# A change to a kernel

A Trainium2 kernel in raw Bass. Each change is traced through the code before it is run; then its result is given, and at the end why.

## The inputs

From the reference program:

~~~python
D_MODEL = 1024
BATCH = 1
SEQ = 512
DEPTH = 1
DEC_BATCH = 8
DEC_SEQ = 8
PAST_LEN = 4096
PAGE_SIZE = 128
N_META = 16
NORM_EPS = 1e-6
CONV_A_DIM = D_MODEL
CONV_A_W = 3
SSD_INNER = 2 * D_MODEL
SSD_HEADDIM = 64
SSD_HEADS = SSD_INNER // SSD_HEADDIM
SSD_STATE = 128
SSD_GROUPS = 4
SSD_HPG = SSD_HEADS // SSD_GROUPS
SSD_CONV_W = 4
SSD_CONV_DIM = SSD_INNER + 2 * SSD_GROUPS * SSD_STATE
SSD_CHUNK = 128
IN_DIM = 3 * CONV_A_DIM + SSD_INNER + SSD_CONV_DIM + SSD_HEADS + 2 * D_MODEL
PEER_HEADS = 8
N_KEYS = 128
N_EXPERTS = N_KEYS * N_KEYS
PEER_TOPK = 16
PEER_QDIM = 256
PEER_HALF = PEER_QDIM // 2
PEER_BLOCK = 256
kernel_name = 'hybrid_shortconv_ssd_peer_step'
_drawn_inputs = setup_inputs
def setup_inputs(seed: int = 0) -> dict:
    key = jax.random.key(seed)
    ks = jax.random.split(key, 32)
    f32 = jnp.float32
    nrm = lambda k, shape, scale: jax.random.normal(k, shape, f32) * scale
    dt_init = jnp.exp(jax.random.uniform(ks[10], (DEPTH, SSD_HEADS), f32, math.log(1e-3), math.log(1e-1)))
    return {
        'x_prompt': nrm(ks[0], (BATCH, SEQ, D_MODEL), 1.0),
        'x_sample': nrm(ks[1], (DEC_BATCH, DEC_SEQ, D_MODEL), 1.0),
        'state_conv_a': nrm(ks[2], (DEPTH, DEC_BATCH, CONV_A_W - 1, CONV_A_DIM), 1.0),
        'state_conv_ssd': nrm(ks[3], (DEPTH, DEC_BATCH, SSD_CONV_W - 1, SSD_CONV_DIM), 1.0),
        'state_ssm': nrm(ks[4], (DEPTH, DEC_BATCH, SSD_HEADS, SSD_HEADDIM, SSD_STATE), 0.1),
        'meta_tokens': nrm(ks[5], (N_META, D_MODEL), 1.0),
        'norm_mix_w': 1.0 + nrm(ks[6], (DEPTH, D_MODEL), 0.02),
        'w_in': nrm(ks[7], (DEPTH, D_MODEL, IN_DIM), D_MODEL ** -0.5),
        'conv_a_w': nrm(ks[8], (DEPTH, CONV_A_W, CONV_A_DIM), CONV_A_W ** -0.5),
        'w_a_out': nrm(ks[9], (DEPTH, CONV_A_DIM, D_MODEL), CONV_A_DIM ** -0.5),
        'ssd_conv_w': nrm(ks[11], (DEPTH, SSD_CONV_W, SSD_CONV_DIM), SSD_CONV_W ** -0.5),
        'ssd_conv_b': nrm(ks[12], (DEPTH, SSD_CONV_DIM), 0.01),
        'ssd_dt_bias': dt_init + jnp.log(-jnp.expm1(-dt_init)),
        'ssd_a_log': jnp.log(jax.random.uniform(ks[13], (DEPTH, SSD_HEADS), f32, 1.0, 16.0)),
        'ssd_d': 1.0 + nrm(ks[14], (DEPTH, SSD_HEADS), 0.1),
        'ssd_norm_w': 1.0 + nrm(ks[15], (DEPTH, SSD_INNER), 0.02),
        'w_ssd_out': nrm(ks[16], (DEPTH, SSD_INNER, D_MODEL), SSD_INNER ** -0.5),
        'w_o': nrm(ks[17], (DEPTH, D_MODEL, D_MODEL), D_MODEL ** -0.5),
        'norm_ffn_w': 1.0 + nrm(ks[18], (DEPTH, D_MODEL), 0.02),
        'peer_w_q': nrm(ks[19], (DEPTH, D_MODEL, PEER_HEADS * PEER_QDIM), D_MODEL ** -0.5),
        'peer_sub_keys': nrm(ks[20], (DEPTH, PEER_HEADS, 2, N_KEYS, PEER_HALF), PEER_HALF ** -0.5),
        'peer_u': nrm(ks[21], (DEPTH, N_EXPERTS, D_MODEL), D_MODEL ** -0.5),
        'peer_v': nrm(ks[22], (DEPTH, N_EXPERTS, D_MODEL), PEER_HEADS ** -0.5),
        'norm_final_w': 1.0 + nrm(ks[23], (D_MODEL,), 0.02),
    }
def setup_inputs(seed=0):
    import zlib
    import numpy as np
    out = dict(_drawn_inputs(seed))
    spreads = {}
    factors = {'ssd_conv_b': 3.666, 'ssd_norm_w': 8.775, 'norm_final_w': 24.361, 'norm_ffn_w': 12.853}
    for name, (base, spread) in spreads.items():
        noise = np.random.default_rng([zlib.crc32(name.encode()), seed]).standard_normal(out[name].shape)
        drawn = base * np.exp(spread * noise) if base else spread * noise
        out[name] = __import__('jax').numpy.asarray(drawn.astype(out[name].dtype))
    for name, factor in factors.items():
        out[name] = (out[name] * factor).astype(out[name].dtype)
    return out
~~~

## The kernel

This version passes the check below. Parts that the changes do not touch are left out, as marked.

~~~python
from contextlib import ExitStack
import concourse.bass as bass
from concourse import mybir
ALU = mybir.AluOpType
ACT = mybir.ActivationFunctionType
AX = mybir.AxisListType
F32 = mybir.dt.float32
F32R = mybir.dt.float32r
BF16 = mybir.dt.bfloat16
F16 = mybir.dt.float16
U32 = mybir.dt.uint32
P = 128
D = 1024
KT = D // P
N_META, SEQ = 16, 512
DEC_B, DEC_L = 8, 8
TP = N_META + SEQ
TS = DEC_B * DEC_L
T = TP + TS
HF = T // 2
HP = TP - HF
TK = T - N_META
HK = TK // 2
EPS = 1e-6
HEADS, HEADDIM, STATE = 32, 64, 128
GROUPS, HPG = 4, 8
GW = HPG * HEADDIM
XT = 2 * D // P
CT = XT + 2 * GROUPS
HA, HS = 2, 3
C0 = N_META - 2 * HA
HC = (T - C0) // 2
LA = HA + TP + DEC_B * (HA + DEC_L)
LS = HS + TP + DEC_B * (HS + DEC_L)
CHUNKS = [(0, N_META)] + [(N_META + P * c, P) for c in range(SEQ // P)] + [(TP, TS)]
NC = len(CHUNKS)
PH, NKEYS, TOPK = 8, 128, 16
HALF = P // 2
SPREAD = 2
PAIR = 4
PARTS = PH // PAIR
NX = P // SPREAD
NS = P + NX
ND = TK - NS
T_ROWS, T_HALF = TK - P, TK - P - HALF
TT = [(T_ROWS, PH), (T_HALF, PH // 2)] + [(t, PH) for t in range(0, T_HALF, P)]
DENSE = [j for j, (t, _) in enumerate(TT) if t < ND]
assert T_HALF % P == 0 and T_HALF <= ND
TB = 16
TW_ = TB // 2
NB = ND // TB
SB = 2 * TB
GI = 8
NG = NKEYS // GI
LOWEST = -3.0e38
NT = 8
NQ = T // NT
TAIL = NKEYS - GI
M_TILE = [None, -5, 7, 32, 57, 82]
UT = [0] + [b - a for a, b in zip(M_TILE[1:], M_TILE[2:])]
M_TOP = M_TILE[-1]
M_LEAD = M_TOP + 2
UB = [(b + 1) * (TAIL - 1 - M_LEAD) // NB - b * (TAIL - 1 - M_LEAD) // NB for b in range(NB)]
M_BLOCK = [M_LEAD + sum(UB[:b]) for b in range(NB + 1)]
M_GATE = M_BLOCK[-1]
HS_ = 4
UG = 7
M_FIRST = -13
UG_FIRST = [1, 0, 1, 0, 1, 0, 1, 0, 1, 0, 1, 0, 1]
assert sum(UG_FIRST) == UG
UG_ALL = 9
M_RING = M_TILE[3] + 9
PICK_LAG = 4
ROW_LAG = 3
N_PICK = PH * TOPK
N_ROW = N_PICK + N_PICK // SPREAD
DOTS_T = [0, 14, 38, 38, 38]
N_SEARCH = sum(DOTS_T)
assert N_SEARCH == N_PICK
N_BESIDE = 24
B_SPREAD = 2
DOTS_B = [0] * B_SPREAD + [(b + 1) * N_BESIDE // (NB - B_SPREAD) - b * N_BESIDE // (NB - B_SPREAD)
                           for b in range(NB - B_SPREAD)]
N_TAIL = N_PICK + N_BESIDE
DOTS_U = [8, 2, 2, 2, 2, 2, 2, 2, 2]
DOTS_V = [2, 2, 2, 2, 2, 2, 2, 2]
assert sum(DOTS_U) + sum(DOTS_V) == N_ROW - N_TAIL
I_SUM = 2 * GI
PART = float(2 ** 15)
assert M_GATE == TAIL - 1
GQ = 4
RECTS = [(0, 1, 16), (1, 4, 8), (4, 8, 4), (8, TOPK, 2)]
PLACES = [sum((b - a) * w for a, b, w in RECTS[:r]) for r in range(len(RECTS) + 1)]
N_CAND = PLACES[-1]
assert all((i + 1) * (w + 1) > TOPK for a, b, w in RECTS for i in range(a, b))
assert all(w == TOPK >> r and PLACES[r] % w == 0 for r, (a, b, w) in enumerate(RECTS))
SEARCH = 6 * 2 * PH * (NKEYS + 192) + 6 * PH * (N_CAND + 192) + 1400 + 2 * 6400
N_DT, N_XBC, N_A, N_Z, N_GB, N_GA, N_AO, N_SO, N_WO, N_WQ = 1, CT, 3 * KT, XT, KT, KT, KT, 2 * KT, KT, 2 * KT
N_PARK = N_A + N_Z + N_GB
N_PRE = 4
N_RAW = 5
WARM = 20
KEEP = 14
Q_RAW = 8
XR = -(-T // P)
U_DT = 0
U_PRE = U_DT + N_DT
U_XBC = U_PRE + N_PRE
U_PARK = U_XBC + N_XBC
U_GA = U_PARK + N_PARK - N_PRE
U_AO = U_GA + N_GA
U_SO = U_AO + N_AO
U_WO = U_SO + N_SO
U_WQ = U_WO + N_WO
N_HALF = 2 * N_WQ
U_PEER = U_WQ + N_HALF
UNITS = U_PEER + 2 * NKEYS
PARKED = [*range(U_PRE, U_XBC), *range(U_PARK, U_GA)]
L_WO = U_SO + KT
L_SHIFT = U_WO - L_WO
TURN0 = 4
RAW = 4
STORED = [b for q in range(2) for a in range(2) for b in range(4 * a + 2 * q, 4 * a + 2 * q + 2)]
COLS = dict(mix=0, ffn=8, fin=16, ca=24, cs=48, cb=144, sn=168, dd=184)
NCOLS = 200
def dots_of(b):
    d0 = N_SEARCH + sum(DOTS_B[:b])
    return range(d0, d0 + DOTS_B[b])
def turned_by(j):
    return sum(i <= j for i in DENSE)
def store_after(B, i):
    left = NB // 2 - 1 - B
    return 6 + i * 3 // GQ if left > 1 else 5 + i // 2 if left else 6
def pair_half(B):
    return (B + NB // 2) % 2
def tail_dots(u):
    after = DOTS_U + DOTS_V
    d0 = N_TAIL + sum(after[:u + 1])
    return range(d0, d0 + after[u + 1])
def sums_of(i):
    return range(max(i - I_SUM, 0) * N_ROW // (NKEYS - I_SUM), max(i - I_SUM + 1, 0) * N_ROW // (NKEYS - I_SUM))
def rows_in_order():
    use = [(k, M_TILE[j] + (i + 1) * UT[j] // (n + 1))
           for j, n in enumerate(DOTS_T) if n for i, k in enumerate(range(sum(DOTS_T[:j]), sum(DOTS_T[:j + 1])))]
    use += [(k, M_BLOCK[b] + UB[b]) for b in range(NB) for k in dots_of(b)]
    use += [(k, TAIL + (k - N_TAIL) * 2 * GI // (N_ROW - N_TAIL)) for k in range(N_TAIL, N_ROW)]
    return use + [(N_ROW + k, TAIL + i) for i in range(I_SUM, NKEYS) for k in sums_of(i)]
ROWS = rows_in_order()
PLACE = {k: j for j, (k, _) in enumerate(ROWS)}
def used_until(j):
    return max(ROWS[j][1] + ROW_LAG, M_FIRST + len(UG_FIRST))
J_RING = UG + sum(used_until(j) < M_RING for j in range(N_ROW))
def slot_of(j):
    if j < J_RING:
        return j % UG
    i = (j - J_RING) % UG_ALL
    return UG + i if i < UG_ALL - UG else (J_RING + i - (UG_ALL - UG)) % UG
def row_before(j):
    if j < J_RING:
        return j - UG if j >= UG else None
    return j - UG_ALL if j >= J_RING + UG_ALL - UG else None
SLOT = [slot_of(j) for j in range(len(ROWS))]
TURN = [SLOT[:j + 1].count(SLOT[j]) for j in range(len(ROWS))]
def gathers_after(m):
    if M_FIRST <= m < M_FIRST + len(UG_FIRST):
        return range(sum(UG_FIRST[:m - M_FIRST]), sum(UG_FIRST[:m - M_FIRST + 1]))
    return [j for j in range(UG, len(ROWS))
            if (M_RING if row_before(j) is None else used_until(row_before(j))) == m]
def trunk(nc, xT, x_rows, units, keys, cols, heads, hist_a, hist_s, ssm_in, rows_u, rows_v,
          yT, new_a, new_s, ssm_p, ssm_s):
    gate_dram = nc.dram_tensor("gate_scratch", [2 * NG, P, NB // 2, GI // 2 * SB], F32).ap()
    spill = nc.dram_tensor("parked_tiles", [N_PARK, P, T], F32).ap()
    act_dram = nc.dram_tensor("activation_scratch", [TAIL, P, ND], F32).ap()
    base = ((nc.sbuf_base + 63) // 64) * 64
    end = nc.sbuf_usable_end
    with ExitStack() as ctx:
        def at(name, off, shape, dt=F32):
            n = 2 if dt in (BF16, F16) else 4
            for s in shape[1:]:
                n *= s
            assert base + off + n <= end, (name, off + n, end - base)
            return nc.alloc_sbuf_tensor_at(name, shape, dt, offset=base + off)
        def sem(name):
            return ctx.enter_context(nc.semaphore(name))
        TW = 4 * T
        LSB, LAB = ((4 * w + 31) // 32 * 32 for w in (LS, LA))
        def stack(start):
            pos = [start]
            def put(name, shape, dt=F32):
                n = 2 if dt in (BF16, F16) else 4
                for s in shape[1:]:
                    n *= s
                r = at(name, pos[0], shape, dt)
                pos[0] += (n + 31) // 32 * 32
                return r
            return put, pos
        const, pos = stack(0)
        ident = const("ident", [P, P])
        A_CAUSAL = pos[0]
        causal = const("causal", [P, P])
        smask = const("smask", [TS, DEC_B, DEC_L])
        rowmask = const("rowmask", [TS, DEC_B])
        iota_i = const("iota_i", [P, P], mybir.dt.int32)
        iota = const("iota", [P, P])
        ones_r = const("ones", [P, P], F32R)
        ones = ones_r[:].bitcast(F32)
        fold = const("fold", [P, HEADS])
        fold2 = const("fold2", [2 * TS, TS])
        col = const("col", [P, NCOLS])
        hd = const("hd", [P, 4])
        A_HIST = pos[0]
        hista = const("hista", [P, KT, DEC_B, HA])
        hists = const("hists", [P, CT, DEC_B, HS])
        newa = const("newa", [P, KT, 1 + DEC_B, HA])
        news = const("news", [P, CT, 1 + DEC_B, HS])
        R_HT = pos[0]
        R_RING = R_HT + 2 * KT * TW
        R_XS = R_RING + (RAW + 4) * 4 * D
        R1 = R_XS + XT * TW
        R_TMP = R1 + 2 * KT * TW
        R_X = R_TMP + 18400
        R_MA = R_X + KT * TW
        h_hi = at("h_hi", R_HT, [P, KT, T], F32R)
        h_lo = at("h_lo", R_HT + KT * TW, [P, KT, T], F32R)
        m_hi = at("m_hi", R1, [P, KT, TK], F32R)
        m_lo = at("m_lo", R1 + KT * TW, [P, KT, TK], F32R)
        g_hi = at("g_hi", R_HT, [P, KT, TK], F32R)
        g_lo = at("g_lo", R_HT + KT * TW, [P, KT, TK], F32R)
        raw = at("raw", R_RING, [P, RAW, D])
        w_hi = at("w_hi", R_RING + RAW * 4 * D, [P, 2, D], F32R)
        w_lo = at("w_lo", R_RING + (RAW + 2) * 4 * D, [P, 2, D], F32R)
        x = at("x", R_X, [P, KT, T])
        xs = at("xs", R_XS, [P, XT, T])
        bc = at("bc", R1, [P, 2 * GROUPS, T])
        tmp = [at(f"tmp{i}", R_TMP + i * TW, [P, T]) for i in range(7)]
        sq, hf = tmp[0:2], tmp[2:4]
        sqa = tmp[2]
        root = at("root", R_TMP + 5 * TW, [NQ, 3, NT])
        root0 = at("root0", R_TMP + 5 * TW + 512, [P, 3, XR])[:]
        spread = at("spread", R_TMP + 6 * TW, [P, T])
        hu_hi = at("hu_hi", R_XS, [P, KT, T], F32R)
        hu_lo = at("hu_lo", R_XS + KT * TW, [P, KT, T], F32R)
        gu_hi = at("gu_hi", R_XS, [P, KT, TK], F32R)
        gu_lo = at("gu_lo", R_XS + KT * TW, [P, KT, TK], F32R)
        R_C = R1 + 2 * GROUPS * TW
        line_s = [at(f"line_s{i}", R_C + i * LSB, [P, LS]) for i in range(2)]
        cv_s = [at(f"cv_s{i}", R_C + (2 + i) * LSB, [P, LS]) for i in range(2)]
        scr, spos = stack(R_C + 4 * LSB)
        dq = scr("dq", [P, T])
        reset = scr("reset", [HEADS, T])
        cum2 = at("cum2", spos[0] - TW, [P, T], F32R)
        dqT = scr("dqT", [P, NC, P])
        NE = NC - 1 + DEC_B
        bde = scr("bde", [HEADS, HEADS, NE])
        dend = scr("dend", [P, HEADS, NE])
        sp = [at(f"sp{i}", spos[0] + i * TW, [HEADS, T]) for i in range(2)]
        rows = [at(f"rows{i}", R1 + i * 4 * D, [P, D]) for i in range(XR - 1)]
        pk = [at(f"pk{i}", spos[0] + 4 * TW + i * 640, [P, T // 4])[:] for i in range(3)]
        rows.append(at("rows_last", spos[0] + 4 * TW + 3 * 640, [P, D]))
        assert spos[0] + 4 * TW + 3 * 640 + 4 * D <= R_X
        prev = scr("prev", [P, 3, DEC_B // 2, GW])
        wT = scr("wT", [P, HPG, P])
        xdt = scr("xdt", [P, GW])
        xde = scr("xde", [P, GW])
        ysb = scr("ysb", [P, GW])
        state = scr("state", [P, GROUPS, GW])
        bTm = scr("bTm", [TS, DEC_B, P])
        cm = scr("cm", [P, DEC_B, TS + DEC_L])
        seg = at("seg", R_C, [P, HPG, P])
        bd = at("bd", R_C + 4 * HPG * P, [P, HPG // 2, P], F32R)
        bT = at("bT", R_C + 8 * HPG * P, [P, P])
        cbm = at("cbm", R_C + 8 * HPG * P + 4 * P, [P, P])
        stage = [scr(f"stage{i}", [P, T]) for i in range(2)]
        v_hi = at("v_hi", R1, [P, KT, T], F32R)
        v_lo = at("v_lo", R1 + KT * TW, [P, KT, T], F32R)
        line_a = at("line_a", R1 + (2 * KT - 1) * TW, [P, LA])
        cxb = [at("cxb0", R_X + 4 * TW, [P, 3, T]), at("cxb1", R_X - 3 * TW, [P, 3, T]), at("cxb2", R_C, [P, 3, T])]
        ma = at("ma", R_MA, [P, KT, TK])
        qu = at("qu", R_MA, [P, Q_RAW, HK])
        sgb = at("sgb", R_X, [P, KT, TK])
        n_hi = at("n_hi", R_XS, [P, XT, T], F32R)
        zb = [at(f"zb{i}", R_X + 4 * i * TW, [P, 4, TK]) for i in range(2)]
        n_lo = at("n_lo", R_HT, [P, XT, T], F32R)
        sqg = [at(f"sqg{i}", R_HT + (XT - 2 + i) * TW, [P, TK]) for i in range(2)]
        mt = [at(f"mt{i}", R_TMP + i * TW, [P, TK]) for i in range(2)]
        q = at("q", R_XS, [P, 2 * PH, TK])
        tk, tpos = stack(R1)
        sc = tk("sc", [P, 2 * PH, NKEYS])
        cand = at("cand", tpos[0], [P, PH, N_CAND])
        eq = tk("eq", [P, 2 * PH, TOPK * TOPK], BF16)
        key_sb = tk("key_sb", [P, 2 * PH, NKEYS])
        top = tk("top", [P, 2 * PH, TOPK])
        topi = tk("topi", [P, 2 * PH, TOPK], U32)
        topf = tk("topf", [P, 2 * PH, TOPK], BF16)
        keyd = tk("keyd", [P, 2 * PH, TOPK], BF16)
        best = tk("best", [P, PH, TOPK])
        besti = tk("besti", [P, PH * TOPK], U32)
        level = tk("level", [P, PH * TOPK], U32)
        widest = tk("widest", [P, 1], U32)
        column = tk("column", [P, PH * TOPK], U32)
        bself = tk("bself", [P, 2, PH * TOPK], BF16)
        marks = tk("marks", [P, 2, TOPK], BF16)
        sm = tk("sm", [P, 2, PH])
        pick = tk("pick", [P, 3, PH * TOPK])
        R_UG = R1 + 2 * 4 * NKEYS * SB
        assert max(tpos[0], R1 + 2 * GI * ND * 4) <= R_UG and R_UG + 5 * 4 * D <= R_X
        late, lpos = stack(A_HIST)
        e_hi0 = late("e_hi0", [P, D], F32R)
        dots = late("dots", [P, N_ROW])
        eid = late("eid", [P, N_ROW], U32)
        coef = at("coef", R_HT + 2 * KT * 4 * TK, [P, N_ROW])
        pick0 = at("pick0", R_XS + 2 * KT * 4 * TK, [P, N_ROW])
        assert 8 * KT * TK + 4 * N_ROW <= 2 * KT * TW
        assert lpos[0] <= R_HT
        mid, mpos = stack(R_MA)
        keyb = mid("keyb", [P, NB, 2, TB], F16)
        partb = at("partb", R_UG + 5 * 4 * D, [P, NB, 2, TB], F16)
        assert R_UG + 5 * 4 * D + 4 * ND <= R_X
        wrest = mid("wrest", [P, ND])
        iota2 = at("iota2", A_CAUSAL, [P, P, 2], F16)
        ge = [mid(f"ge{i}", [P, ND]) for i in range(2)]
        ug = [at(f"ug{i}", R_UG + i * 4 * D, [P, D]) if i < 5 else mid(f"ug{i}", [P, D]) for i in range(UG)]
        assert 4 * Q_RAW * HK <= mpos[0] - R_MA
        e_hi1 = mid("e_hi1", [P, D], F32R)
        ug += [at(f"ug{UG + i}", R_XS + 14 * TB * P + i * 4 * D, [P, D]) for i in range(UG_ALL - UG)]
        assert 14 * TB * P + (UG_ALL - UG) * 4 * D <= 2 * KT * 4 * TK
        g_sum = at("g_sum", R_UG, [P, KT, P])
        g_spread = at("g_spread", R_XS + 12 * TB * P, [P, KT, SPREAD, NX])
        osb = at("osb", R_UG, [P, D])
        osb_x = at("osb_spread", R_UG + 4 * D, [P, D])
        stacked = (fold if SPREAD == 4 else fold2)[:]
        e_hi = [e_hi0[:], e_hi1[:], w_hi[:, 1, :], w_hi[:, 0, :]]
        oh = at("oh", R_XS, [P, 2, 3, TW_, P, 2], F16)
        gt = at("gt", R1, [P, 2, NKEYS, SB])
        p_hi = [at("p_hi0", R1, [P, GI, ND], F32R), at("p_hi1", R_HT, [P, GI, ND], F32R)]
        p_lo = [at("p_lo0", R1 + 4 * GI * ND, [P, GI, ND], F32R),
                at("p_lo1", R_HT + 4 * GI * ND, [P, GI, ND], F32R)]
        abuf = at("abuf", R_XS, [P, 2, GI // 2, ND])
        gbuf = at("gbuf", R_XS + 4 * GI * ND, [P, 2, NB // 2, GI // 2, SB])
        yo = at("yo", R_XS, [P, KT, TK])
        ps = ctx.enter_context(nc.psum_tensor("ps", [P, 8, 512], F32))
        acc = [ps[:, 0:2, 0:HF], ps[:, 2:4, 0:HF]]
        acck = [ps[:, 0:2, 0:HK], ps[:, 2:4, 0:HK]]
        accc = [ps[:, 0:2, 0:HC], ps[:, 2:4, 0:HC]]
        ssp = ps[:, 4:6, 0:HF]
        inv = ps[:, 6:8, 0:HF]
# ... lines 347 to 350 left out
        T_END = CHUNKS[-2][0]
# ... lines 352 to 362 left out
        def queried(j):
            return ps[:, (U_WQ - L_SHIFT + j) % 2 if j else 2, 0:HK]
# ... lines 365 to 478 left out
        def halves(a):
            return a.rearrange("p (a t) -> p a t", a=2)
        def squares_of(i):
            return sqg[i % 4 // 3][:] if i < XT else sq[i % 2][:, 0:TK]
        def kept(a):
            return a[:, N_META:]
        def pieces(a, line, h):
            tail = line[:, h + TP:].rearrange("p (b r) -> p b r", b=DEC_B)
            return [(a[:, 0, :], line[:, h:h + HF]), (a[:, 1, 0:HP], line[:, h + HF:h + TP]),
                    (a[:, 1, HP:HF].rearrange("p (b r) -> p b r", b=DEC_B), tail[:, :, h:])]
        def sample_view(a):
            return a.rearrange("p (b r) -> p b r", b=DEC_B)
        def line_out(cv, h):
            return sample_view(cv[:, h + TP:])[:, :, 0:DEC_L]
        def normed_rows(r, k, n):
            return halves(hf[k % 2][:, 0:n]) if k % 2 else ps[:, 4:6, 0:n // 2]
        def to_end(t0, n):
            b = int(t0 >= T_END)
            return ps[0:HEADS, 4 + b, t0 - b * T_END:t0 - b * T_END + n]
        def parked_columns(b):
            return slice(0, T) if b < N_PRE else slice(C0, T) if b < N_A else slice(0, TK)
        def cxb_of(i):
            return 2 if i == 0 else (i - 1) % 2
        def c_(name, i):
            return col[:, COLS[name] + i:COLS[name] + i + 1]
        @block.sync
        def _(sp_):
# ... lines 506 to 517 left out
            def stream(n, r):
                sp_.wait_ge(s_w, n - RAW + 1)
                sp_.dma_start(raw[:, r, :], units[bass.ds(n, 1)].rearrange("a p k -> (a p) k")).then_inc(ld[r], 16)
            def store_gates(B, i):
                sp_.wait_ge(s_gt, 2 * B + 2)
                gs = slice(2 * NG // GQ * i, 2 * NG // GQ * (i + 1))
                h = pair_half(B)
                sp_.dma_start(gate_dram[gs, :, B].rearrange("g p a -> p g a"),
                              gt[:, h].rearrange("p (g i) t -> p g (i t)", g=2 * NG)[:, gs]).then_inc(s_gs[h], 16)
            i0, i1 = (U_PEER + M_LEAD) // RAW, -(-(U_PEER + TAIL + GI) // RAW)
            with sp_.Fori(1, i0) as i:
                for r in range(RAW):
# ... lines 530 to 544 left out
        def _(pool):
            chain = [0]
            def link(ins):
                chain[0] += 1
                ins.then_inc(s_pc, 1)
                pool.wait_ge(s_pc, chain[0])
# ... lines 551 to 570 left out
            def split_unit(r, s, landed, used, hi_done):
                pool.wait_ge(ld[r], landed)
                if used is not None:
                    pool.wait_ge(s_unit, used)
                pool.sem_inc(s_wbeg, 1)
                pool.tensor_scalar(w_hi[:, s, :], raw[:, r, :], 1.0, 1.0, ALU.mult, ALU.mult).then_inc(s_whi, 1)
                pool.wait_ge(s_whi, hi_done)
                pool.tensor_tensor(w_lo[:, s, :], raw[:, r, :], w_hi[:, s, :].bitcast(F32), ALU.subtract)\
                    .then_inc(s_w, 1)
# ... lines 580 to 586 left out
            def gather(j):
# ... lines 588 to 594 left out
                elif k == N_PICK:
                    pool.wait_ge(s_eid, PARTS + 1)
                table, k = (rows_u, k) if k < N_ROW else (rows_v, k - N_ROW)
                pool.indirect_dma_start(
                    out=ug[SLOT[j]][:], out_offset=None, in_=table,
# ... lines 600 to 611 left out
        def _(pe):
# ... lines 613 to 630 left out
            def part(n, k0, k1, mov=(h_hi, h_lo), L=None):
                L = n if L is None else L
                if k0 == 0:
                    if L >= 2:
                        pe.wait_ge(s_accf[L % 2], L // 2)
                    pe.wait_ge(s_w, n + 1)
                unit(n, L, *mov, ks=(k0, k1))
            def tile(n, L, mov_hi, mov_lo, units_=1):
                if L >= 2:
                    pe.wait_ge(s_accf[L % 2], L // 2)
                for u in range(units_):
                    pe.wait_ge(s_w, n + u + 1)
                    unit(n + u, L, mov_hi, mov_lo, u * KT, u == 0, u == units_ - 1)
            def turn_sums(squares, last_one):
                nq = TK // NT
                for i in range(NT):
                    last = mm(turned[0:nq, i:i + 1], squares[:, i * nq:(i + 1) * nq],
                              ones[:, 0:1], start=not last_one and i == 0, stop=last_one and i == NT - 1)
                if last_one:
                    last.then_inc(s_turn, 1)
            def added_squares(r):
                pe.wait_ge(s_sqa, (KT - 2) * (r - GROUPS))
                turn_sums(sqa, False)
            def last_squares(r):
                pe.wait_ge(s_sq, XT + KT * (r - GROUPS))
                turn_sums(squares_of(XT + KT - 1), True)
            def group_added(g):
                pe.wait_ge(s_sga, 2 * g + 2)
                turn_sums(sqg[0], False)
            def group_last(g):
                pe.wait_ge(s_sq, 4 * g + 4)
                turn_sums(sqg[1], True)
            def spread_out(r):
                pe.wait_ge(s_diag, r + 1)
                nq, w = (TK // NT, HK) if r else (P, HF)
                for h in range(2):
                    last = mm(inv[:, h, 0:w], ones[0:nq, :], spread[0:nq, h * w:(h + 1) * w], start=True, stop=True)
                last.then_inc(s_inv, 1)
            def first_tile(n, L, mov, ready):
                units_ = mov[0].shape[1] // KT
                for k in range(KT * units_):
                    u, k1 = divmod(k, KT)
                    pe.wait_ge(ready, k + 1)
                    if k == 0:
                        pe.wait_ge(s_accf[L % 2], L // 2)
                    if k1 == 0:
                        pe.wait_ge(s_w, n + u + 1)
                    unit(n + u, L, *mov, u * KT, u == 0, u == units_ - 1, ks=(k1, k1 + 1))
            def as_ready(n, L, mov, ready, count):
                for k in range(KT):
                    pe.wait_ge(ready, count + k + 1)
                    part(n, k, k + 1, mov, L)
# ... lines 683 to 845 left out
            def expert_unit(m, c, half, mov, t0, parts=None):
                expert_part(m, c, half, accp[(L0 + c) % 2], mov, slice(t0, t0 + ND), parts=parts)
            def query_half(j, mov, ks=(0, KT), parts=None, ready=0):
                m = j - N_HALF
                t0 = HK if j < N_WQ else 0
                expert_part(m, m % HS_, (L0 + m) // 2, queried(j), mov, slice(t0, t0 + HK), ks, parts, ready)
            def first_scores(c):
                if c == 0:
                    pe.wait_ge(s_key, 16)
                    pe.wait_ge(s_qs, Q_RAW)
                else:
                    pe.wait_ge(s_q, N_WQ - Q_RAW)
                for i in range(2 * PAIR * c, 2 * PAIR * (c + 1)):
                    last = mm(ps[:, 4 + i // 4, i % 4 * P:(i % 4 + 1) * P], q[:, i, T_ROWS:TK], key_sb[:, i, :],
                              start=True, stop=True)
                last.then_inc(s_sc, 1)
            def scores(j):
                t0, heads = TT[j]
                for i in range(2 * PH):
                    r, p0, n = i, 0, P
                    if heads < PH:
                        r, p0, n = i % (2 * heads), i // (2 * heads) * HALF, HALF
                    last = mm(ps[p0:p0 + n, 4 + r // 4, r % 4 * P:(r % 4 + 1) * P], q[:, i, t0:t0 + n],
                              key_sb[:, i, :], start=True, stop=True)
                last.then_inc(s_sc, 1)
            def turn_rows(i, columns, out):
                pe.wait_ge(s_gp, i + 1)
                for k in range(KT):
                    last = pe.transpose(out[:, k // 4, k % 4 * P:(k % 4 + 1) * P], columns[:, k], ident[:])
                last.then_inc(s_hr, 1)
# ... lines 876 to 897 left out
            def activations(m):
                expert_unit(m, m % HS_, (L0 + m) // 2, (g_hi, g_lo), 0)
            def picks(j):
                pe.wait_ge(s_scs, PARTS - 1 + min(j + 2, len(TT)))
                pe.wait_ge(s_pk, j + 1)
                parts = [slice(0, P)] if TT[j][1] == PH else [slice(0, HALF), slice(HALF, P)]
                for i in range(3):
                    for p_ in parts:
                        n = p_.stop - p_.start
                        to = (1, 0, 2)[i] * P
                        last = mm(S0[p_, to:to + n], pick[p_, i, 0:n], ident[p_, p_], start=True, stop=True)
                last.then_inc(s_pkT, 1)
            for j in range(1, len(TT)):
                for m in range(max(M_TILE[j], 0), M_TILE[j + 1]):
                    if m == M_TILE[j] + PICK_LAG and j - 1 in DENSE:
                        picks(j - 1)
                    if m == M_TILE[j] + PICK_LAG + 2 and j + 1 < len(TT):
                        pe.wait_ge(s_q, N_HALF - Q_RAW)
                        pe.wait_ge(s_scs, PARTS + j)
# ... lines 917 to 920 left out
            def gates(b, par, first):
                pe.wait_ge(s_oh, b + 1)
                if not first:
                    pe.wait_ge(s_gt, b)
                for j in range(TB):
                    a, c = divmod(j, 2)
                    for i in range(2):
                        last = mm(ps[:, 4 + j // 4, j % 4 * P:(j % 4 + 1) * P], oh[:, par, 2, a, :, c],
                                  oh[:, par, i, a, :, c], start=i == 0, stop=i == 1)
                last.then_inc(s_gm, 1)
# ... lines 931 to 947 left out
            def outputs(g, par):
                with pe.Fori(0, KT // HS_) as j:
                    pe.wait_ge(s_p, g * GI + GI)
                    for c in range(HS_):
                        expert_unit(g * KT + j * HS_ + (NKEYS + c), c, g * (KT // 2) + j * 2 + (L0 + NKEYS + c) // 2,
                                    (p_hi[par], p_lo[par]), 0)
# ... lines 954 to 979 left out
        def _(act):
            chain = [0]
            def link(ins):
                chain[0] += 1
                ins.then_inc(s_ac, 1)
                act.wait_ge(s_ac, chain[0])
            def square(i, src):
                a = i - XT
                if a >= 0 and a % KT >= 2:
                    act.wait_ge(s_sqa, a // KT * (KT - 2) + max(a % KT - 2, 1))
                elif a < 0 and i % 4 in (1, 2):
                    if i > 1:
                        act.wait_ge(s_sga, i // 4 * 2 + i % 4 - 1)
                    act.activation(ssp[:, :, 0:HK], halves(src), ACT.Square).then_inc(s_sq, 1)
                    return
                elif i >= 4 > a + 4:
                    act.wait_ge(s_turn, i // 4)
                act.activation(squares_of(i), src, ACT.Square).then_inc(s_sq, 1)
            def deviation(r):
                act.wait_ge(s_vt, r + 1)
                rt = root[0:TK // NT] if r else root0
                act.activation(rt[:, 1, :], rt[:, 0, :], ACT.Sqrt).then_inc(s_std, 1)
            def hi_parts(r, out, ks=(0, KT)):
                for k in range(*ks):
                    act.wait_ge(s_hf, r * KT + k + 1)
                    act.activation(halves(out[:, k, :]), normed_rows(r, k, out.shape[2]), ACT.Copy).then_inc(s_hhi, 1)
            def unscaled_hi(w, k, out):
                act.activation(out[:, k, :], x[:, k, T - out.shape[2]:], ACT.Copy, scale=c_(w, k)).then_inc(s_uhi, 1)
            def stage_copy(b):
                n = PARKED[b]
                if b >= 2:
                    act.wait_ge(s_parked[b % 2], 16 * (b // 2))
                act.wait_ge(s_unit, n + 1)
                f = ACT.Copy if b < N_A else ACT.Silu if b < N_A + N_Z else ACT.Sigmoid
                a = acc if b < N_PRE else accc if b < N_A else acck
                act.activation(halves(stage[b % 2][:, parked_columns(b)]), a[n % 2], f).then_inc(s_accf[n % 2], 1)
            def stage_out(b):
                cols_ = parked_columns(b)
                act.dma_start(spill[b][:, cols_], stage[b % 2][:, cols_]).then_inc(s_parked[b % 2], 16)
            def scaled_out(b):
                act.wait_ge(s_scl, b + 1)
                stage_out(b)
            def park(b):
                n = PARKED[b]
                stage_copy(b)
                act.wait_ge(s_accf[n % 2], n // 2 + 1)
                stage_out(b)
# ... lines 1027 to 1105 left out
            def load_cxb(i):
                act.dma_start(cxb[cxb_of(i)][:, :, C0:], spill[3 * i:3 * i + 3, :, C0:].rearrange("a p t -> p a t"))\
                    .then_inc(s_cxb[cxb_of(i)], 16)
            def load_states(k):
                act.dma_start(prev[:, k % 3], ssm_in[:, k // 2, k % 2 * 4:k % 2 * 4 + 4]).then_inc(s_pl[k % 3], 16)
            def store_states(k):
                act.wait_ge(s_snew, 2 * k + 2)
                act.dma_start(ssm_s[:, k // 2, k % 2 * 4:k % 2 * 4 + 4], prev[:, k % 3]).then_inc(s_po[k % 3], 16)
            def stored_states(k):
                act.wait_ge(s_po[k % 3], 16 * (k // 3 + 1))
# ... lines 1116 to 1161 left out
            def load_z(g):
                z0 = N_A + 4 * g
                act.dma_start(zb[g % 2][:], spill[z0:z0 + 4, :, 0:TK].rearrange("a p t -> p a t"))\
                    .then_inc(s_zl[g % 2], 16)
            def gate_a(i):
                n = U_GA + i
                act.wait_ge(s_unit, n + 1)
                act.activation(halves(ma[:, i, :]), acck[n % 2], ACT.Sigmoid).then_inc(s_accf[n % 2], 1)
            def first_tap(i):
                act.wait_ge(s_la, i + 1)
                act.activation(cv_a[:, C0 + HA:LA - HA], line_a[:, C0 + HA:LA - HA], ACT.Copy, scale=c_("ca", 3 * i))\
                    .then_inc(s_vtap, 1)
# ... lines 1174 to 1194 left out
            def group_squares(g):
                for j in range(4 * g, 4 * g + 4):
                    act.wait_ge(s_gz, j + 1)
                    square(j, kept(xs[:, j, :]))
                if g + 2 < GROUPS:
                    load_z(g + 2)
                else:
                    i0 = 4 * (g - 2)
                    b0 = N_A + N_Z + i0
                    act.wait_ge(s_parked[last_b % 2], 16 * (last_b // 2 + 1))
                    act.dma_start(sgb[:, i0:i0 + 4, :], spill[b0:b0 + 4, :, 0:TK].rearrange("a p t -> p a t"))\
                        .then_inc(s_gbl[g - 2], 16)
# ... lines 1207 to 1222 left out
            def expert_hi(m, i=None, quads=1):
                n = U_PEER + m
                step = 0 if i is None else i * (4 * quads)
                act.wait_ge(ld[n % RAW], 16 * (n // RAW + 1) + (step * 4 if i is not None else 0))
                act.wait_ge(s_unit, n - HS_ + 1 + step)
                act.activation(e_hi[m % HS_], raw[:, n % RAW, :], ACT.Copy).then_inc(s_ehi, 1)
# ... lines 1229 to 1235 left out
            def query_copy(j, out):
                act.wait_ge(s_unit, U_WQ + j + 1)
                return act.activation(out, queried(j), ACT.Copy)
            def unscaled_query(j):
                query_copy(j, qu[:, j, :]).then_inc(s_qu, 1)
                act.wait_ge(s_qu, j + 1)
                act.sem_inc(s_accf[(U_WQ - L_SHIFT + j) % 2], 1)
                expert_hi(j + HS_ - N_HALF)
# ... lines 1244 to 1258 left out
            def first_scores_out(c):
                act.wait_ge(s_sc, c + 1)
                rows_ = slice(2 * PAIR * c, 2 * PAIR * (c + 1))
                act.activation(sc[:, rows_].rearrange("p (a b) k -> p a (b k)", a=2),
                               ps[:, 4 + 2 * c:6 + 2 * c, :], ACT.Copy).then_inc(s_scs, 1)
            def first_exp(c):
                act.wait_ge(s_be, c + 1)
                act.activation(best[:, 0:PAIR], best[:, 0:PAIR], ACT.Exp).then_inc(s_bx, 1)
            def scores_out(j):
                nb = TT[j][1] // 2
                act.wait_ge(s_sc, PARTS + j)
                act.wait_ge(s_scf, PARTS + j - 1 if j > 1 else 1)
                act.activation(sc[:, 0:4 * nb].rearrange("p (a b) k -> p a (b k)", a=nb), ps[:, 4:4 + nb, :],
                               ACT.Copy).then_inc(s_scs, 1)
# ... lines 1273 to 1291 left out
            def gelu(m, half, b, first=False):
                par = (L0 + b) % 2
                if not first and m < TAIL:
                    act.wait_ge(s_as[b], half * 16)
                act.wait_ge(s_unit, U_PEER + 1 + m)
                if m >= TAIL:
                    u = m - TAIL
                    act.activation(abuf[:, u // 4, u % 4, :], accp[par], ACT.Gelu).then_inc(s_accf[par], 1)
                    return
# ... lines 1301 to 1304 left out
            def activated(m):
                gelu(m, m // 2, m % 2, m < 2)
                expert_hi(m + HS_)
            def picks_out(j):
                act.wait_ge(s_pkT, turned_by(j))
                n = min(P, ND - TT[j][0])
                here = slice(TT[j][0], TT[j][0] + n)
                blocks = slice(TT[j][0] // TB, (TT[j][0] + n) // TB)
                turned_picks = S0[:, 0:3 * P].rearrange("p (a t) -> p a t", a=3)[:, :, 0:n]
                act.activation(keyb[:, blocks].rearrange("p b i t -> p i b t"),
                               turned_picks[:, 0:2].rearrange("p i (b t) -> p i b t", t=TB), ACT.Copy)
                act.activation(partb[:, blocks, 0], turned_picks[:, 2].rearrange("p (b t) -> p b t", t=TB),
                               ACT.Copy, scale=PART)
                act.activation(wrest[:, here], turned_picks[:, 2], ACT.Copy, scale=PART).then_inc(s_pks, 1)
            for j in range(1, len(TT)):
                m0, n = M_TILE[j], UT[j]
                heads = TT[j][1]
                for m in range(max(m0, 0), m0 + n):
# ... lines 1323 to 1330 left out
            def gates_out(b):
                B, part_ = b // 2, b % 2
                act.wait_ge(s_gm, b + 1)
                if B >= 2 and part_ == 0:
                    act.wait_ge(s_gs[pair_half(B)], 16 * GQ * (B // 2))
                act.activation(gt[:, pair_half(B), :, part_ * TB:(part_ + 1) * TB],
                               ps[:, 4:8, :].rearrange("p a (t i) -> p i (a t)", i=P),
                               ACT.Copy, scale=1.0 / PART).then_inc(s_gt, 1)
# ... lines 1339 to 1345 left out
            def load_acts(g, hb):
                act.dma_start(abuf[:, hb], act_dram[bass.ds((g - 1) * GI + hb * (GI // 2), GI // 2)]
                              .rearrange("m p t -> p m t")).then_inc(s_al[hb], 16)
            def load_gates(g, hb, blocks=NB // 2):
                act.dma_start(gbuf[:, hb, 0:blocks].rearrange("p b i t -> p b (i t)"),
                              gate_dram[bass.ds(g * 2 + hb, 1), :, 0:blocks].rearrange("a p b i -> (a p) b i"))\
                    .then_inc(s_gl[hb], 16)
# ... lines 1353 to 1355 left out
            for hb in range(2):
                load_gates(0, hb, NB // 2 - 1)
            for m in range(M_GATE, TAIL):
                activated(m)
            def load_half(g, hb):
                load_acts(g, hb)
                load_gates(g, hb)
            def act_part(g, u, first=False):
                if u % 4 == 0 and not first:
                    act.wait_ge(s_al[u // 4], g * 16)
                if first:
                    act.wait_ge(s_accf[(L0 + u) % 2], (L0 + TAIL + u) // 2 + 1)
                if not first or u >= 2:
                    act.wait_ge(s_p, g * GI + (u - 1))
                act.activation(prod[u % 2], abuf[:, u // 4, u % 4, :], ACT.Copy).then_inc(s_ap, 1)
            def hi_part(g, u, par):
                act.wait_ge(s_pm, g * GI + u + 1)
                act.activation(p_hi[par][:, u, :], prod[u % 2], ACT.Copy).then_inc(s_phi, 1)
            for u in range(GI):
                gelu(TAIL + u, (TAIL + u) // 2, u % 2)
                if u == 0:
                    act.wait_ge(s_gt, NB)
                    for hb in range(2):
                        act.activation(gbuf[:, hb, NB // 2 - 1], gt[:, 1, hb * (GI // 2):(hb + 1) * (GI // 2), :],
                                       ACT.Copy).then_inc(s_gc, 1)
                expert_hi(TAIL + u + HS_)
                if u == 3:
                    act.wait_ge(s_ud, N_TAIL)
                    act_part(0, 0, True)
                    act_part(0, 1, True)
# ... lines 1386 to 1391 left out
                if u == 5:
                    act.wait_ge(s_as[0], 8 * TAIL)
                    act.wait_ge(s_as[1], 8 * TAIL)
                    act.wait_ge(s_gs[1], 16 * GQ * ((NB // 2 + 1) // 2))
                    act.wait_ge(s_pm, GI // 2)
# ... lines 1397 to 1415 left out
            group(1, 1, True)
            act.wait_ge(s_ud, N_ROW)
            act.activation(dots[:], dots[:], ACT.Gelu).then_inc(s_act, 1)
            with act.Fori(1, NG // 2 - 1) as i:
# ... lines 1420 to 1422 left out
            group(NG - 1, 1, False)
            act.wait_ge(s_ud, 2 * N_ROW)
            act.activation(osb[:].rearrange("p (a t) -> p a t", a=2), acc_rows, ACT.Copy).then_inc(s_osb, 1)
            act.activation(osb_x[:].rearrange("p (a t) -> p a t", a=2), acc_spread, ACT.Copy)
            for i in range(SPREAD):
                a = slice(i * NX, (i + 1) * NX)
                last = act.activation(stacked[a, :], ident[a, a], ACT.Copy)
# ... lines 1430 to 1443 left out
        def _(dve):
            chain = [0]
            def link(ins):
                chain[0] += 1
                ins.then_inc(s_dc, 1)
                dve.wait_ge(s_dc, chain[0])
            tt_, ts_, stt = dve.tensor_tensor, dve.tensor_scalar, dve.scalar_tensor_tensor
            def inverse_root(r, v, i, w):
                dve.wait_ge(s_vt, r + 1)
                dve.wait_ge(s_std, r + 1)
                link(dve.reciprocal(i, i))
                link(tt_(w, i, i, ALU.mult))
                link(tt_(w, w, v, ALU.mult))
                link(ts_(w, w, -0.5, 1.5, ALU.mult, ALU.add))
                link(tt_(i, i, w, ALU.mult))
            def diagonals(nq, n, i):
                return tt_(spread[0:nq, 0:n * nq].rearrange("p (a b) -> p a b", a=n),
                           ident[0:nq, 0:nq].unsqueeze(1).to_broadcast([nq, n, nq]),
                           i.unsqueeze(2).to_broadcast([nq, n, nq]), ALU.mult)
            def rsqrt(r, scale):
                nq = TK // NT
                v, i, w = (root[0:nq, k, :] for k in range(3))
                dve.wait_ge(s_turn, r)
                ts_(v, turned[0:nq], scale, EPS, ALU.mult, ALU.add).then_inc(s_vt, 1)
                inverse_root(r, v, i, w)
                diagonals(nq, NT, i).then_inc(s_diag, 1)
# ... lines 1470 to 1485 left out
            def unscaled_lo(i0, w, k, hi, lo):
                dve.wait_ge(s_uhi, i0 + k + 1)
                stt(lo[:, k, :], x[:, k, T - lo.shape[2]:], c_(w, k), hi[:, k, :].bitcast(F32), ALU.mult, ALU.subtract)\
                    .then_inc(s_u, 1)
# ... lines 1490 to 1510 left out
            def scale_parked(k):
                b = {0: 0, 4: 1, 7: 2}.get(k)
                if b is None:
                    return
                scale_stage(b)
            def scale_stage(b):
                n = PARKED[b]
                dve.wait_ge(s_accf[n % 2], n // 2 + 1)
                a = halves(stage[b % 2][:])
                tt_(a, a, inv[:], ALU.mult).then_inc(s_scl, 1)
# ... lines 1521 to 1562 left out
            for j in range(CT):
# ... lines 1564 to 1568 left out
                W = LS - HS
# ... lines 1570 to 1576 left out
            def head_rows(s):
                t0, n = CHUNKS[s // GROUPS]
                h0 = s % GROUPS * HPG
                half = HPG // 2
                tt_(bd[:, :, 0:n], fold[:, h0:h0 + half].unsqueeze(2).to_broadcast([P, half, n]),
                    cum2[:, t0:t0 + n].bitcast(F32).unsqueeze(1).to_broadcast([P, half, n]), ALU.mult)\
                    .then_inc(s_bd, 1)
# ... lines 1584 to 1592 left out
                    def per_head(i, w, n=n):
                        return dqT[0:n, c, i * 32 + g * HPG:i * 32 + (g + 1) * HPG].unsqueeze(2)\
                            .to_broadcast([n, HPG, w])
# ... lines 1596 to 1667 left out
            def v_low(i):
                dve.wait_ge(s_vhi, i + 1)
                tt_(kept(v_lo[:, i, :]), kept(v_f), kept(v_hi[:, i, :]).bitcast(F32), ALU.subtract).then_inc(s_v, 1)
            def gate_tile(g, j):
                xj = kept(xs[:, 4 * g + j, :])
                tt_(xj, xj, zb[g % 2][:, j, :], ALU.mult).then_inc(s_gz, 1)
            for i in range(KT):
# ... lines 1675 to 1678 left out
                C, X, B = (cxb[cxb_of(i)][:, a, :] for a in range(3))
# ... lines 1680 to 1702 left out
            def gate_group(g):
                dve.wait_ge(s_zl[g % 2], 16 * (g // 2 + 1))
                for j in range(4):
                    gate_tile(g, j)
            def group_add(g, j):
                dve.wait_ge(s_sq, 4 * g + j + 1)
                if j == 2:
                    dve.wait_ge(s_sga, 2 * g + 1)
                a = halves(sqg[0][:])
                tt_(a, a, ssp[:, :, 0:HK], ALU.add).then_inc(s_sga, 1)
            def branch_a_out(i):
                dve.wait_ge(s_unit, U_AO + i + 1)
                tt_(halves(ma[:, i, :]), halves(ma[:, i, :]), acck[(U_AO + i) % 2], ALU.mult)\
                    .then_inc(s_accf[(U_AO + i) % 2], 1)
            def group_added(g):
                for j in (1, 2):
                    group_add(g, j)
            def group_root(g):
                rsqrt(1 + g, 1.0 / GW)
                if g + 1 < GROUPS:
                    gate_group(g + 1)
                    group_added(g + 1)
# ... lines 1725 to 1745 left out
            for j in range(KT):
                L = U_SO + j
# ... lines 1748 to 1756 left out
            def add_squares(r, k):
                dve.wait_ge(s_sq, XT + KT * (r - GROUPS - 1) + k + 1)
                if k == 1:
                    tt_(sqa[:, 0:TK], squares_of(XT), squares_of(XT + 1), ALU.add).then_inc(s_sqa, 1)
                else:
                    dve.wait_ge(s_sqa, (KT - 2) * (r - GROUPS - 1) + k - 1)
                    tt_(sqa[:, 0:TK], sqa[:, 0:TK], squares_of(XT + k), ALU.add).then_inc(s_sqa, 1)
            for j in range(KT):
                L = L_WO + j
# ... lines 1766 to 1805 left out
            def row_landed(k):
                j = PLACE[k]
                dve.wait_ge(s_ug[SLOT[j]], 16 * TURN[j])
                return ug[SLOT[j]][:].rearrange("p (a t) -> p a t", a=2)
            def row_dot(k):
                rows = row_landed(k)
                dve.tensor_tensor_reduce(rows, rows, h_rows if k < N_PICK else h_beside if k < N_TAIL else h_spread, 1.0, 0.0, ALU.mult, ALU.add, dots[:, k:k + 1])\
                    .then_inc(s_ud, 1)
            def row_sum(k):
                rows = row_landed(N_ROW + k)
                a = acc_rows if k < N_PICK else acc_spread
                if k % N_PICK:
                    dve.wait_ge(s_ud, PLACE[N_ROW + k])
                    stt(a, rows, coef[:, k:k + 1], a, ALU.mult, ALU.add).then_inc(s_ud, 1)
                else:
                    ts_(a, rows, coef[:, k:k + 1], None, ALU.mult).then_inc(s_ud, 1)
# ... lines 1822 to 1837 left out
            def parted_weights(j):
                dve.wait_ge(s_pks, turned_by(j))
                here = slice(TT[j][0], min(TT[j][0] + P, ND))
                blocks = slice(here.start // TB, here.stop // TB)
                rest = wrest[:, here].rearrange("p (b t) -> p b t", t=TB)
                link(tt_(partb[:, blocks, 1], rest, partb[:, blocks, 0], ALU.subtract))
# ... lines 1844 to 1906 left out
            for j, (t0, heads) in enumerate(TT[1:], 1):
# ... lines 1908 to 1910 left out
                def step(cols):
                    passed[0] += cols * 8 // heads
                    if due and passed[0] * (DOTS_T[j] + 1) >= SEARCH * (DOTS_T[j] - len(due) + 1):
                        row_dot(due.pop(0))
                search(PARTS + j, 0, heads, step, turned_by(j - 1))
                dve.sem_inc(s_pk, 1)
                if heads < PH:
                    for i in range(SPREAD):
                        to = slice(i * NX, (i + 1) * NX)
                        own0, pick_0 = i * NX // HALF * HALF + HALF - NX, i * NX % HALF
                        own, here = slice(own0, own0 + NX), slice(pick_0, pick_0 + N_ROW - N_PICK)
                        dve.tensor_copy(pick0[to, N_PICK:], pick[own, 2, here])
                        last = stt(dots[to, N_PICK:], pick[own, 0, here], float(NKEYS), pick[own, 1, here],
# ... lines 1924 to 1930 left out
            dve.wait_ge(s_sc, PARTS - 1 + len(TT))
            spread_cols = (a[:, :, ND:T_ROWS].bitcast(F32).unsqueeze(2).to_broadcast([P, KT, SPREAD, NX])
                           for a in (g_hi, g_lo))
            tt_(g_spread[:], *spread_cols, ALU.add).then_inc(s_gp, 1)
# ... lines 1935 to 1944 left out
            dve.wait_ge(s_hr, 3)
            for k in tail_dots(-1):
                row_dot(k)
            dve.wait_ge(s_gt, NB)
            L0 = U_PEER - L_SHIFT + NKEYS
            def add_tile(g, u):
                p_ = (L0 + u) % 2
                dve.wait_ge(s_unit, g * KT + (U_PEER + NKEYS + u + 1))
                xu = x[:, u, N_META:N_META + ND]
                tt_(xu, xu, accp[p_], ALU.add).then_inc(s_x2, 1)
                dve.wait_ge(s_x2, g * KT + u + 1)
                dve.sem_inc(s_accf[p_], 1)
            def expert_gate(i):
                g, u = divmod(i, GI)
                dve.wait_ge(s_ap, i + 1)
                if u % 4 == 0:
                    dve.wait_ge(s_gl[u // 4], g * 16 + 16)
                    if g == 0:
                        dve.wait_ge(s_gc, u // 4 + 1)
                v = prod[u % 2].rearrange("p (n t) -> p n t", t=SB)
                tt_(v, v, gbuf[:, u // 4, :, u % 4, :], ALU.mult).then_inc(s_pm, 1)
            def expert_low(i):
                g, u = divmod(i, GI)
                dve.wait_ge(s_phi, i + 1)
                tt_(p_lo[g % 2][:, u, :], prod[u % 2], p_hi[g % 2][:, u, :].bitcast(F32), ALU.subtract)\
                    .then_inc(s_p, 1)
            expert_gate(0)
            for u in range(GI):
# ... lines 1973 to 1977 left out
                expert_low(u)
                for k in tail_dots(u):
                    row_dot(k)
            for i in range(GI, NKEYS):
                if i < I_SUM:
                    for k in tail_dots(i):
                        row_dot(k)
                if i == I_SUM:
# ... lines 1986 to 2020 left out
def inputs_of(x_prompt, x_sample, state_conv_a, state_conv_ssd, state_ssm, meta_tokens, norm_mix_w, w_in,
# ... lines 2022 to 2024 left out
    A = lambda a: np.asarray(a)
    tokens = np.concatenate([A(meta_tokens), A(x_prompt)[0], A(x_sample).reshape(TS, D)], 0)
    xT = np.ascontiguousarray(tokens.reshape(T, KT, P).transpose(2, 1, 0))
    def tiles(w):
        return w.reshape(KT, P, -1, P).transpose(2, 1, 0, 3).reshape(-1, P, D)
# ... lines 2030 to 2058 left out
    heads = np.ascontiguousarray(np.tile(np.stack([A(ssd_dt_bias)[0], A(ssd_a_log)[0]], 1), (P // HEADS, 1)))
# ... lines 2060 to 2067 left out
OUTS = dict(yT=(P, KT, TK), new_a=(P, KT, 1 + DEC_B, HA), new_s=(P, CT, 1 + DEC_B, HS),
            ssm_p=(P, GROUPS, GW), ssm_s=(P, GROUPS, DEC_B, GW))
def outputs_of(yT, new_a, new_s, ssm_p, ssm_s):
    import numpy as np
    y = yT.transpose(2, 1, 0).reshape(TK, D)
    conv = lambda a: np.ascontiguousarray(a.transpose(2, 3, 1, 0)).reshape(1, 1 + DEC_B, a.shape[3], -1)
    na, ns = conv(new_a), conv(new_s)
    sp = ssm_p.transpose(1, 2, 0).reshape(1, 1, HEADS, HEADDIM, STATE)
    ss = ssm_s[:, :, np.argsort(STORED)].transpose(2, 1, 3, 0).reshape(1, DEC_B, HEADS, HEADDIM, STATE)
    c = np.ascontiguousarray
    return (c(y[:SEQ])[None], c(y[SEQ:]).reshape(DEC_B, DEC_L, D), c(na[:, :1]), c(ns[:, :1]), c(sp),
            c(na[:, 1:]), c(ns[:, 1:]), c(ss))
def kernel(**inputs):
    import numpy as np
    import concourse.bacc as bacc
    from concourse.bass_utils import run_bass_kernel_spmd
    nc = bacc.Bacc("TRN2", target_bir_lowering=False, num_devices=1)
    arrays = inputs_of(**inputs)
    args = [nc.dram_tensor(k, a.shape, mybir.dt.from_np(a.dtype), kind="ExternalInput").ap()
            for k, a in arrays.items()]
    args += [nc.dram_tensor(k, s, F32, kind="ExternalOutput").ap() for k, s in OUTS.items()]
    trunk(nc, *args)
    r = run_bass_kernel_spmd(nc, [arrays], core_ids=[0])
    return outputs_of(**{k: r.results[0][k] for k in OUTS})
~~~

## The check

Each version is built for the chip and then run in the instruction-level simulator with its race detector on. The run must end, and the outputs must be finite and agree with the reference within bounds. A version can fail by a data race, a semaphore race, a deadlock, NaN or inf, wrong values, a read of memory that it has not written, or a refusal by the build. The simulator fills memory that was never written with NaN and refuses most reads of bytes that still belong to an earlier tile.

## Change 1, to the kernel above

~~~diff
--- before.py
+++ after.py
@@ -36,7 +36,7 @@
 NC = len(CHUNKS)
 PH, NKEYS, TOPK = 8, 128, 16
 HALF = P // 2
-SPREAD = 2
+SPREAD = 4
 PAIR = 4
 PARTS = PH // PAIR
 NX = P // SPREAD
@@ -56,7 +56,7 @@
 NT = 8
 NQ = T // NT
 TAIL = NKEYS - GI
-M_TILE = [None, -5, 7, 32, 57, 82]
+M_TILE = [None, -5, 6, 28, 50, 72]
 UT = [0] + [b - a for a, b in zip(M_TILE[1:], M_TILE[2:])]
 M_TOP = M_TILE[-1]
 M_LEAD = M_TOP + 2
@@ -82,8 +82,8 @@
 DOTS_B = [0] * B_SPREAD + [(b + 1) * N_BESIDE // (NB - B_SPREAD) - b * N_BESIDE // (NB - B_SPREAD)
                            for b in range(NB - B_SPREAD)]
 N_TAIL = N_PICK + N_BESIDE
-DOTS_U = [8, 2, 2, 2, 2, 2, 2, 2, 2]
-DOTS_V = [2, 2, 2, 2, 2, 2, 2, 2]
+DOTS_U = [0, 1, 1, 1, 1, 1, 1, 1, 1]
+DOTS_V = [0, 0, 0, 0, 0, 0, 0, 0]
 assert sum(DOTS_U) + sum(DOTS_V) == N_ROW - N_TAIL
 I_SUM = 2 * GI
 PART = float(2 ** 15)
~~~

### Trace

1. The diff, in order.
- `SPREAD` 2 → 4: `NX` 64 → 32, `NS` 192 → 160, `ND` 384 → 416, `NB` 24 → 26, `N_ROW` 192 → 160. It resizes `keyb`, `partb`, `wrest`, `ge`, `p_hi/p_lo`, `abuf`, `gbuf`, both scratches, and `DENSE`.
- `M_TILE`: `UT` = [0,11,22,22,22], `M_LEAD` 84 → 74, `M_RING` 41 → 37, 45 units for 26 blocks.
- `DOTS_U`, `DOTS_V`: 8 tail dots, none at u = -1.

2. Asserts. `T_HALF` = 384 ≤ 416. The dots sum to 8 = 160 - 152. `M_GATE` = 74 + 45 = 119 = `TAIL - 1`. `R1 + 26624` is within `R1 + 32768`; `partb` ends at R1 + 54912, below `R_X` = R1 + 56288; 36864 + 640 ≤ 37888. All hold.

3. Total space. Constants 4064, histories 5984, `R_HT` 10048, `R_RING` 47936, `R_XS` 80704, `R1` 118592, `R_X` 174880, `R_MA` 193824. `mid` takes 4·1664 + 3·4096 = 18944, ending at 212768. Per the Trainium skill's SBUF page about 208 KiB (212992) is usable. Past `mid` that leaves 224 bytes less `base`, which is unseen; nothing shows a refusal.

4. Is the newly dense tile 1 handled? `DENSE` = [1,2,3,4]. `picks(1)` runs at m = 10 with two 64-row parts, columns 0:64, landing on partitions 0-63 and 64-127 of `S0`. `picks_out(1)` takes n = min(128, 32) = 32, blocks 24:26. The wait is `s_scs` ≥ 4, while scores(2) went out at m = 1; `s_pk` ≥ 2 follows search 1. Counts agree.

5. Are spread picks taken from the right rows? For i = 0..3, `own0` = 32, 32, 96, 96 and `pick_0` = 0, 32, 0, 32, each 32 wide. Partitions 32-63 hold tokens 416-447, which equal `ND:T_ROWS`. `g_spread` is [8,4,32], and `fold` is [P,32]. Correct.

6. Can slots starve? Last dot of tile 1 is at position 5; its slot predecessor at 0 frees it after m = 3, before PE halts at 10. Tail rows at places 152 and 159 follow 143 and 150, released at 108 and 120. The first sum rows follow at 136. This closes.

7. Gate stores. Pairs B = 0..12, `pair_half` = (B+13)%2. Half 1 gets B even: seven stores, and `(NB // 2 + 1) // 2` = 7. For B = 2 one earlier store is awaited, for B = 12 six. The final pair is in half 1, where `gt[:, 1, ...]` reads. The place where `store_after` is applied is left out.

8. Which live bytes does the larger `gbuf` cover? Offsets from `R_XS`:
- `oh`: 0..24576.
- `g_spread`: 12·16·128 = 24576..28672.
- `abuf`: 0..13312.
- `gbuf`: 4·8·416 = 13312, size 2·13·4·32·4 = 13312, to 26624. Formerly 12288..24576, ending exactly where `g_spread` starts.
- `ug[7]`: 28672 up, untouched.
So `load_gates(0, 1, 12)` writes 19968..26112, and 24576..26112 belongs to `g_spread`.

9. Is `g_spread` dead by then? `turn_rows` reads its columns on PE. DVE waits `s_hr` ≥ 3 before the tail dots, so three turnings exist; the operands have `h_rows`, `h_beside`, `h_spread`. `h_beside` serves dots 128..151 during the blocks. ACT waits `s_ud` ≥ `N_TAIL` before filling `prod`, which suggests that `prod` takes over those banks. `h_spread` would then need banks among 4-7, which `gates` fills and `gates_out` drains through block 25. The third turning of `g_spread` therefore falls at the end of the blocks.

10. Does anything order that read against the DMA? ACT issues `for hb in range(2): load_gates(0, hb, NB // 2 - 1)` before `activated(119)`. Its necessary order against `oh` is the end of the last gates, earlier than a turning that follows those gates on PE. No printed ACT line before it waits on `s_hr`. DVE's own `s_hr` wait does not hold ACT back, and the `s_ud` wait comes later, at u == 3. Lines 1353-1355 are left out and could hold a wait; the passing layout needed none, since the buffers only touched. Bytes written while PE may read them form a race.

11. Other overlaps. `abuf` now enters `oh` parity 1 by 1024 bytes, but only after the gates. `p_lo[0]` reaches R1 + 26624 over `gt` half 1, whose stores must be over first; the lines before DVE's `expert_low(u)`, which could hold that wait, are left out.

12. Weighing. Shapes, counts and indices fit `SPREAD` = 4. The tight space total stays unproven. The strongest fault is the gate load over `g_spread` with no printed order against the third turning. A data race is forecast, with the unseen lines before the load as the main doubt.

Verdict before the run: it fails with a data race (chance of passing: 40 in 100).

### Result

The version deadlocked.

~~~text
DeadlockException: Deadlock detected!
simulate(): machine quiescent with 10 timeline(s) still parked — deadlock:
  Core 0: ACT waits for PE, PE waits for PL, PL waits for DVE, DVE waits for ACT.
  The program has branches, so an instruction said to be still to come may never run.
  Core 0: ACT is stuck at I-17780 (Activation, kernel.py:1299): unit_used (Sem107) is 269 and must be >= 270. PE I-14360 (Matmult, kernel.py:842) would add 1, but comes 24 instructions after I-14336, where PE is stuck; 35 more instructions would add to it.
  Core 0: PE is stuck at I-14336 (EventSemaphore, just before kernel.py:842): weights_split (Sem106) is 269 and must be >= 270. PL I-1737 (TensorTensor, kernel.py:605) would add 1, but comes 3 instructions after I-1733, where PL is stuck; 131 more instructions would add to it.
  Core 0: PL is stuck at I-1733 (RegisterMove, just before kernel.py:598): rows_read (Sem231) is 152 and must be >= 153. DVE I-22918 (ISA, kernel.py:1812) would add 1, but comes 2 instructions after I-21080, where DVE is stuck; 167 more instructions would add to it.
  Core 0: DVE is stuck at I-21080 (TensorTensor, kernel.py:1969): expert_hi (Sem238) is 0 and mu
~~~

## Trying a fix

The message names a ring of waits. ACT wants `unit_used` 270, which is `U_PEER + 1 + m` with `U_PEER` = 145, so it stands in `gelu` at m = 124. PE lacks `weights_split` 270 from PL. PL lacks `rows_read` 153: the slot of place 152 must be read. DVE waits for `expert_hi` at 0 (the text is cut there), in `expert_low(0)`; ACT's first `hi_part` likely follows that `gelu`.

The first tail row, k = 152, has use 120 and is released at 123, before unit 124. `DOTS_U` = [0, 1, ...] reads it only after `expert_low(0)`. Formerly eight dots preceded that loop. Dot 153, due at 125 but read at u = 1, has the same slip.

A repair must read both earlier. `DOTS_U` alone misplaces them; delaying `ROW_LAG` would shift every gather.

~~~diff
--- before.py
+++ after.py
@@ -83,5 +83,5 @@
                            for b in range(NB - B_SPREAD)]
 N_TAIL = N_PICK + N_BESIDE
-DOTS_U = [0, 1, 1, 1, 1, 1, 1, 1, 1]
+DOTS_U = [2, 0, 0, 1, 1, 1, 1, 1, 1]
 DOTS_V = [0, 0, 0, 0, 0, 0, 0, 0]
 assert sum(DOTS_U) + sum(DOTS_V) == N_ROW - N_TAIL
~~~

Dots 152 and 153 now run before `expert_gate(0)`, so the gathers after units 123 and 125 find them read. Their rows replace places 143 and 144, released well before 120. Dot 154 stays at u = 2 with release 127, as dot 164 did in the passing version; later dots have more room. The sum stays 8. The remaining risk is a hidden second fault, chiefly the gate load over `g_spread` from steps 8 to 10, or a left-out count. Chance of passing: 64 in 100.

The patched version passed the check.

The run confirms that the circle is gone; the patched version was not run on a chip. The patch cures the fault by putting two of the eight tail dots back into the batch before the loop; dot 153 was not tested alone. That dot 153 "has the same slip" is not shown, and the printed waits speak against it. ACT's `act.wait_ge(s_pm, GI // 2)` at u == 5 needs `act_part(0, 3)` before it, and that waits for `expert_low(1)`. So `expert_low(1)` should need no unit after m = 125, whose split comes ahead of the gather after 125. The lines around ACT's first `hi_part` are left out, but the message settles its order: ACT stands at the `gelu` of m = 124 with `expert_hi` still at 0, so that `hi_part` comes after it. "A repair must read both earlier" is false: by the same rule later dates in `rows_in_order` would also serve. `ROW_LAG` would not shift "every gather": the first `UG` follow `UG_FIRST`.

## Why change 1 failed

The refill of a tail dot's slot follows `used_until`, whose date `ROWS` computes evenly from `TAIL` without looking at `DOTS_U`. Pool, one in-order stream, both waits there for the dot and splits later weights, so each date must leave the splits that the dot needs ahead of the refill. Before the change, the batch in `tail_dots(-1)` protected the earliest dates.

The rule comes from code and message. A chip would hang too; the Trainium skill's page on hangs lists an unsatisfiable set of semaphore waits as a cause.

The trace in hindsight. Step 6 failed. It checked "152 and 159 follow 143 and 150", the rows before them, but not who overwrites 152. That is place 161 (`row_before(161)` = 152), a sum row. "The first sum rows follow at 136" speaks of use (place 160 at 136, place 161 at 137), not of the gather of place 161, which comes after m = 123. The step assumed that the dated use matched DVE's real order. Printed `tail_dots(u)` after `expert_low(u)`, the empty `tail_dots(-1)`, and Pool also doing the splits would have shown the gap. Before the change, dot 160, the first one left inside the loop, was dated 123, releasing at 126.

Steps 8 to 10 found a real address overlap of `gbuf` and `g_spread`, but step 9 inferred the time of the third turning from suggestive waits, and step 10 made that a race, on which step 12 and the verdict rest. The deadlocked run had passed that load with none reported, and the patched version keeps the layout and passes. The overlap was ordered, or at least not caught.

To carry over. When a change moves work or its scheduled dates, compare each row's scheduled release with the instruction that really frees it. If the engine holding the refill wait also feeds the chain leading to that instruction, check that all it must feed comes ahead of that wait.
